# Retention, windowed attention and gated multi-branch mixing over normalised token features

A Trainium2 kernel in Tile, and a series of changes to it. Each change is traced through the code, then its result is given.

The kernel is a list of `Step` objects walked in order: matrix-product steps, two halves per weight unit, and modulation steps from `ada_chunk`. Weights stream on the sync queue into three `raw` slots, those of the product steps are split into a high and a low part (`wH`, `wL`), and `mm3` accumulates three tensor-engine products into a tile in one of eight PSUM slots. Most of the normalisation, rotary embedding, attention and gating runs in generators in `bgq`, advanced by `pump(s.rate)` at the end of every step and emptied by `drain()`. Large activations live in tags `c0` upward of pool `rg`, one slot each, so a region is reused only after its earlier tile's last access. The order in which the Python code emits writes and reads decides the dependencies and the order in which tiles of one tag take their slot.

## The inputs

The reference program's inputs, by name, type and shape:

~~~text
x: float32 [1, 256, 2048]
c: float32 [1, 2048]
ctx: float32 [1, 256, 2048]
c_ctx: float32 [2048]
norm_gain: float32 [2, 2048]
ada_w: float32 [2, 2048, 6144]
ada_b: float32 [2, 6144]
ret_w_in: float32 [1, 2048, 12288]
ret_decay_logit_fwd: float32 [1, 8]
ret_decay_logit_bwd: float32 [1, 8]
ret_norm_gain: float32 [1, 4096]
ret_w_out: float32 [1, 4096, 2048]
attn_w_in: float32 [1, 2048, 5120]
attn_q_gain: float32 [1, 128]
attn_k_gain: float32 [1, 128]
attn_sink: float32 [1, 16]
attn_w_out: float32 [1, 2048, 2048]
mem_2: float32 [1, 256, 2048]
norm_in_g_2: float32 [1, 2048]
norm_mem_g_2: float32 [2048]
w_in_2: float32 [1, 2048, 17408]
w_mem_kv_2: float32 [1, 2048, 2048]
w_proj_a_2: float32 [1, 1024, 2048]
w_proj_b_2: float32 [1, 512, 2048]
w_proj_m_2: float32 [1, 1024, 2048]
w_out_2: float32 [1, 2048, 2048]
norm_final_g_2: float32 [2048]
~~~

## The kernel

This version passes the check below. Parts that the changes do not touch are left out, as marked.

~~~python
from collections import deque
from contextlib import ExitStack
import numpy as np
import concourse.bass as bass
import concourse.tile as tile
from concourse import mybir
from concourse._compat import with_exitstack
F16 = mybir.dt.float16
F32 = mybir.dt.float32
F32R = mybir.dt.float32r
AF = mybir.ActivationFunctionType
ALU = mybir.AluOpType
AX = mybir.AxisListType
P = 128
D = 2048
NT = 256
KT = D // P
EPS = 1e-6
NEG = -1e30
C_ID = 0
C_RROPE = 128
C_AROPE = C_RROPE + 1024
C_SROPE = C_AROPE + 512
C_MWIN = C_SROPE + 512
C_MCAUS = C_MWIN + 512
C_MDIL = C_MCAUS + 512
C_END = C_MDIL + 3 * 512
# ... lines 28 to 57 left out
    def mask(ok):
        return np.where(ok, f(0), f(NEG)).astype(f).reshape(P, -1)
# ... lines 60 to 73 left out
class Step:
    def __init__(self, unit, half, fn):
        self.unit, self.half, self.fn = unit, half, fn
        self.pre, self.post = [], []
        self.rate = 1
        self.w = None
@with_exitstack
def kernel_body(ctx: ExitStack, tc: tile.TileContext, A: dict, out: bass.AP, tap=None, stop=None):
    nc = tc.nc
    V, S, PE, G, SY = nc.vector, nc.scalar, nc.tensor, nc.gpsimd, nc.sync
    cp = ctx.enter_context(tc.tile_pool(name="cp", bufs=1))
    rg = ctx.enter_context(tc.tile_pool(name="rg", bufs=1))
    tp = ctx.enter_context(tc.tile_pool(name="tp", bufs=1))
    wp = ctx.enter_context(tc.tile_pool(name="wp", bufs=3))
    ps_g = ctx.enter_context(tc.tile_pool(name="ps_g", bufs=8, space=bass.MemoryType.PSUM))
    dp = ctx.enter_context(tc.tile_pool(name="dp", bufs=1, space=bass.MemoryType.DRAM))
# ... lines 90 to 94 left out
    def reg(i, shape, dt=F32):
        return rg.tile([P] + list(shape), dt, tag=f"c{i}", name=nm(f"c{i}"))
    def et(shape=(512,), dt=F32):
        return tp.tile([P] + list(shape), dt, tag="e", name=nm("e"), bufs=4)
    def bt(shape=(512,), dt=F32):
        return tp.tile([P] + list(shape), dt, tag="b", name=nm("b"), bufs=5)
    def rrt(shape, dt=F32):
        return tp.tile([P] + list(shape), dt, tag="rr", name=nm("rr"))
    def iot_(shape, dt=F32):
        return tp.tile([P] + list(shape), dt, tag="io", name=nm("io"))
    def st(shape):
        return tp.tile([P] + list(shape), F32, tag="s", name=nm("s"), bufs=12)
    def pg(shape=(512,)):
        return ps_g.tile([P] + list(shape), F32, tag="g", name=nm("g"))
    def pa(shape=(512,)):
        return ps_g.tile([P] + list(shape), F32, tag="g", name=nm("a"))
    def const(shape, name, dt=F32):
        return cp.tile([P] + list(shape), dt, tag=name, name=name)
    def f32(ap):
        return ap.bitcast(F32)
# ... lines 115 to 117 left out
    def mm3(ps, a, b, start, stop):
        PE.matmul(ps, a[0], b[0], start=start, stop=False)
        PE.matmul(ps, a[0], b[1], start=False, stop=False)
        PE.matmul(ps, a[1], b[0], start=False, stop=stop)
    bgq = deque()
    steps = []
    def pump(n):
        while n and bgq:
            try:
                next(bgq[0])
                n -= 1
            except StopIteration:
                bgq.popleft()
    def drain():
        while bgq:
            pump(1)
    flags = set()
# ... lines 135 to 137 left out
    def ada_unit(W, r0, c0, fn):
        steps.append(Step(Unit([(0, 512, W[r0 : r0 + 512, c0 : c0 + 512])]), None, fn))
    def gemm(W, units, cols, mode, prov, done, nt=2, interleave=None, narrow=False):
        box = {}
        mine = []
        nm_ = 4 if mode == "B" else nt
        nk = 4 * len(units)
# ... lines 145 to 173 left out
        for u in units:
            un = Unit([(o, n, W[u * 512 : u * 512 + 512, c0 : c0 + n]) for o, (c0, n) in _offs(cols)])
            for half in range(2):
                s = Step(un, half, make(hs, u, half))
                steps.append(s)
                mine.append(s)
                hs += 1
            if interleave:
                interleave()
        return mine
    def _offs(cols):
        o, r = 0, []
# ... lines 186 to 192 left out
    def rows(t, r0, ap, n):
        S.dma_start(t[r0 : r0 + n, :], ap.rearrange("(r p) -> r p", p=P))
# ... lines 195 to 242 left out
    V.tensor_copy(vec1, tv[:, 32:128])
    def gen_vectors():
        tv2 = pa([P])
        PE.transpose(tv2[:, 0:98], v2[0:98, :], ident[0:98, 0:98])
        V.tensor_copy(vec2, tv2[:, 0:98])
        yield
        log_sigmoid()
        yield
# ... lines 251 to 267 left out
    def ada_chunk(l, c, after=None):
        box = {}
        W = A["ada_w"][l]
        def unit(u):
            def fn(raw):
                if u == 0:
                    box["ps"] = pa()
                for j in range(4):
                    PE.matmul(
                        box["ps"][32 * j : 32 * j + 32, :],
                        cT[:, 4 * u + j, :],
                        raw[:, j, :],
                        start=u == 0,
                        stop=u == 3,
                        tile_position=(0, 32 * j),
                    )
                if u == 3:
                    bgq.appendleft(fin())
            return fn
        def fin():
            e = et()
            S.copy(e, box["ps"])
            yield
            yield
            t = pa([4, 4, 32])
            for f in range(4):
                PE.transpose(t[:, f], e[:, f * P : f * P + P], ident)
            m = st([4, 2])
            V.tensor_reduce(m, t[:, :, :, 0:2].rearrange("p f j i -> p f i j"), axis=AX.X, op=ALU.add)
            which, f0 = c // 4, (c % 4) * 4
            b0 = l * 48 + c * 4
            dst = mods[l][which][:, f0 : f0 + 4, :]
            bias = adab[:, b0 : b0 + 4].unsqueeze(2).to_broadcast([P, 4, 2])
            if which == 1:
                gb = ngain[:, l * 16 + f0 : l * 16 + f0 + 4].unsqueeze(2).to_broadcast([P, 4, 2])
                V.tensor_tensor(m, m, bias, op=ALU.add)
                V.scalar_tensor_tensor(dst, m, 1.0, gb, op0=ALU.add, op1=ALU.mult)
            else:
                V.tensor_tensor(dst, m, bias, op=ALU.add)
            if after:
                after()
        return [lambda u=u: ada_unit(W, u * 512, c * 512, unit(u)) for u in range(4)]
    mkD = dp.tile([8, P, NT], F32, name="mkD")
    mvD = dp.tile([2, P, 1024], F32, name="mvD")
    xD = dp.tile([4, P, 4, 512], F32, name="xD")
    yD = dp.tile([8, P, 4, 512], F32, name="yD")
    x1D = dp.tile([2, P, 8, NT], F32, name="x1D")
# ... lines 315 to 335 left out
    for f2 in range(8):
# ... lines 337 to 341 left out
        for i in range(2):
            f = 2 * f2 + i
            H, L = mH[f // 8][:, f % 8], mL[f // 8][:, f % 8]
            S.activation(H, ps[:, i], AF.Copy, scale=memg[:, f : f + 1])
            V.scalar_tensor_tensor(L, ps[:, i], memg[:, f : f + 1], f32(H), op0=ALU.mult, op1=ALU.subtract)
    def gen_mem():
        q = const([2, 4], "mq")
        for t in range(2):
            row_sums(nat[t], q[:, t])
            yield
        row_rstd(rcm, q, 2)
        yield
        spread_rows(rbm, rcm, 2)
        yield
    xT = [reg(i, [4, 512]) for i in (8, 9, 10, 11)]
    def gen_x():
        q = const([4, 4], "xq")
        for t in range(4):
            row_sums(xn[t], q[:, t])
            yield
        r = st([4])
        row_rstd(r, q, 4)
        yield
        spread_rows(rb0, r, 4)
        yield
        for f in range(16):
            ps = pa()
            for t in range(4):
                PE.transpose(ps[:, t * P : t * P + P], xn[t][:, f * P : f * P + P], ident)
            if f % 2:
                S.copy(xT[f // 4][:, f % 4], ps)
            else:
                V.tensor_copy(xT[f // 4][:, f % 4], ps)
            if f % 4 == 3:
                G.dma_start(xD[f // 4], xT[f // 4])
            yield
# ... lines 378 to 393 left out
    def mem_k(c):
        def done(ps):
            for m in range(4):
                e = et([NT])
                V.tensor_tensor(e, ps[m], rbm, op=ALU.mult)
                G.dma_start(mkD[c * 4 + m], e)
        return dict(
            W=A["w_mem_kv_2"][0], cols=[(c * 512, 512)], mode="B",
            prov=lambda kt: [(mH[kt // 8][:, kt % 8], mL[kt // 8][:, kt % 8], 0, NT)], done=done, narrow=True,
        )
    def mem_v(c):
        def done(ps):
            for m in range(2):
                e = et()
                S.activation(e, ps[m], AF.Copy, scale=rcm[:, m : m + 1])
                G.dma_start(mvD[m][:, c * 512 : c * 512 + 512], e)
        return dict(
            W=A["w_mem_kv_2"][0], cols=[(1024 + c * 512, 512)], mode="A",
# ... lines 412 to 423 left out
    def xprov(kt):
        return [(xH[kt // 4][:, kt % 4], xL[kt // 4][:, kt % 4], 0, 512)]
# ... lines 426 to 430 left out
    R = {}
    def ret_qk_done(h):
        def done(ps):
            qkH = R["qkH"] = reg(8, [4, 512], F32R)
            qkL = R["qkL"] = reg(9, [4, 512], F32R)
            for m in range(4):
                e = et([2, NT])
                sw, raw = e[:, 0], e[:, 1]
                S.copy(sw[0:64], ps[m][64:128, 0:NT])
                S.copy(sw[64:128], ps[m][0:64, 0:NT])
                V.tensor_tensor(raw, ps[m][:, 0:NT], R["rope"][:, 0, m % 2], op=ALU.mult)
                V.tensor_tensor(sw, sw, R["rope"][:, 1, m % 2], op=ALU.mult)
                V.tensor_tensor(raw, raw, sw, op=ALU.add)
                S.copy(qkH[:, m, NT:512], ps[m][:, NT:512])
                V.tensor_sub(qkL[:, m, NT:512], ps[m][:, NT:512], f32(qkH[:, m, NT:512]))
                split(raw, qkH[:, m, 0:NT], qkL[:, m, 0:NT])
            bgq.append(ret_S(h))
        return done
    def ret_v_done(h):
        def done(ps):
            R["vH"] = reg(10, [4, 512], F32R)
            R["vL"] = reg(11, [4, 512], F32R)
            for m in range(4):
                split(ps[m], R["vH"][:, m], R["vL"][:, m])
            bgq.append(ret_PV(h))
        return done
    def ret_g_done(h):
        def done(ps):
            sg = R["sg"] = reg(12, [4, 512])
            for m in range(4):
                S.activation(sg[:, m], ps[m], AF.Silu)
            bgq.append(ret_Y(h))
        return done
    def ret_S(h):
        qkH, qkL = R["qkH"], R["qkL"]
        E = bt([384])
# ... lines 467 to 475 left out
        PH = R["PH"] = reg(14, [1536], F32R)
        PL = R["PL"] = reg(15, [1536], F32R)
# ... lines 478 to 495 left out
        for t in range(2):
            for d in range(2):
                mm3(
                    ps[:, t],
                    (qkH[:, 2 + d, t * P : t * P + P], qkL[:, 2 + d, t * P : t * P + P]),
                    (qkH[:, d, 0:NT], qkL[:, d, 0:NT]),
                    d == 0,
                    d == 1,
                )
        raw = bt()
        for t in range(2):
            u0 = P - P * t
            V.scalar_tensor_tensor(raw[:, t * NT : t * NT + NT], ps[:, t], 0.0625, E[:, u0 : u0 + NT], op0=ALU.mult, op1=ALU.mult)
        split(raw, PH[:, 1024:1536], PL[:, 1024:1536])
        yield
    def sum_bc(acc, n, w, r=None):
        aH, aL = bt([w], F32R), bt([w], F32R)
        split(acc, aH, aL)
        yield
        ps = pa([w])
        PE.matmul(ps, ones, aH, start=True, stop=False)
        PE.matmul(ps, ones, aL, start=False, stop=True)
        r = bt([w]) if r is None else r
        S.activation(r, ps, AF.Sqrt, scale=1.0 / n, bias=epsb)
        V.reciprocal(r, r)
        return r
    def ret_PV(h):
        vH, vL, PH, PL = R["vH"], R["vL"], R["PH"], R["PL"]
        o = R["o"] = reg(13, [4, 512])
        acc = None
        for j in range(4):
            ps = pa()
            for t in range(2):
                mm3(
                    ps,
                    (vH[:, 2 + t, j * P : j * P + P], vL[:, 2 + t, j * P : j * P + P]),
                    (PH[:, t * 512 : t * 512 + 512], PL[:, t * 512 : t * 512 + 512]),
                    t == 0,
                    False,
                )
            for t in range(2):
                c = 1024 + t * NT
                mm3(
                    ps[:, 0:NT],
                    (vH[:, t, j * P : j * P + P], vL[:, t, j * P : j * P + P]),
                    (PH[:, c : c + NT], PL[:, c : c + NT]),
                    False,
                    t == 1,
                )
            S.copy(o[:, j], ps)
            sq = bt()
            S.activation(sq, ps, AF.Square)
            if acc is None:
                acc = sq
            else:
                V.tensor_tensor(acc, acc, sq, op=ALU.add)
            yield
        R["r"] = yield from sum_bc(acc, 512, 512)
        yield
    def ret_Y(h):
        o, r, sg = R["o"], R["r"], R["sg"]
        for j in range(4):
            V.scalar_tensor_tensor(o[:, j], o[:, j], retg[:, h * 4 + j : h * 4 + j + 1], r, op0=ALU.mult, op1=ALU.mult)
            V.tensor_tensor(o[:, j], o[:, j], sg[:, j], op=ALU.mult)
            if j % 2:
                yield
        G.dma_start(yD[h], o)
        yield
    def at(step, fn):
        step.pre.append(fn)
    ada0 = [ada_chunk(0, c) for c in range(12)]
    ada1 = [ada_chunk(1, c) for c in range(12)]
    bgq.append(gen_mem())
    bgq.append(gen_vectors())
    def spread(queue):
        def f(n=1):
            for _ in range(n):
                if queue:
                    queue.popleft()()
        return f
    def queue_h(j):
        bgq.append(gen_h(j))
    def x_load(t):
        SY.dma_start(xn[t], A["x" if t < 2 else "ctx"][0, (t % 2) * P : (t % 2) * P + P, :])
    aq = deque(f for c in (4, 0, 5, 1, 6, 2, 7, 3) for f in ada0[c])
    sp = spread(aq)
    mine = []
    for kw in (mem_k(0), mem_k(1), mem_v(0), mem_v(1)):
        mine += gemm(units=range(4), interleave=sp, **kw)
    for t in range(4):
        at(mine[4 + 2 * t], lambda t=t: x_load(t))
    at(mine[13], lambda: bgq.append(gen_x()))
    at(mine[18], lambda: queue_h(0))
    steps[-1].post.append(lambda: queue_h(1))
    for s in steps:
        s.rate = 2
    part = {}
    def part_out(name, region):
        def done(ps):
            t = part[name] = reg(region, [4, 512])
            for m in range(4):
                S.copy(t[:, m], ps[m])
        return done
    def part_in(name, done):
        def f(ps):
            for m in range(4):
                V.tensor_tensor(ps[m], ps[m], part[name][:, m], op=ALU.add)
            done(ps)
        return f
    def qk_cols(h):
        return [(h * 256, 256), (2048 + h * 256, 256)]
    def v_cols(h):
        return [(4096 + h * 512, 512)]
    def g_cols(h):
        return [(8192 + h * 512, 512)]
    sp(4)
    s2 = len(steps)
    gemm(rW, range(0, 2), qk_cols(0), "B", xprov, part_out("qk", 13), interleave=lambda: sp(4))
    at(steps[s2], drain)
    steps[s2 + 5].post.append(lambda: queue_h(2))
    w2 = iter((3, 1))
    gemm(rW, range(0, 2), v_cols(0), "A", xprovA, part_out("v", 12), nt=4, interleave=lambda: sp(next(w2)))
    steps[-1].post.append(lambda: queue_h(3))
    s3 = len(steps)
    gemm(rW, range(2, 4), qk_cols(0), "B", xprov, part_in("qk", ret_qk_done(0)))
    at(steps[s3], lambda: drain_until("h2"))
    at(steps[s3 + 2], lambda: (drain_until("h3"), drain(), load_rrope()))
    gemm(rW, range(2, 4), v_cols(0), "A", xprovA, part_in("v", ret_v_done(0)), nt=4)
    adaq = deque(x for c in ada0[8:12] + ada1 for x in c)
    sp = spread(adaq)
    for h in range(8):
        if h:
            gemm(rW, range(4), qk_cols(h), "B", xprov, ret_qk_done(h), interleave=sp)
            gemm(rW, range(4), v_cols(h), "A", xprovA, ret_v_done(h), nt=4, interleave=sp)
        gemm(rW, range(4), g_cols(h), "B", xprov, ret_g_done(h), interleave=sp)
    oW = A["ret_w_out"][0]
    yH, yL = [None] * 4, [None] * 4
    X1 = {}
    ystage = deque()
    def yprov(kt):
        h = (kt // 4) % 4
        return [(yH[h][:, kt % 4], yL[h][:, kt % 4], 0, 512)]
    def y_load(kt):
        e = (rrt if (kt // 2) % 2 == 0 else iot_)([2, 512])
        G.dma_start(e, yD[kt // 4][:, kt % 4 : kt % 4 + 2])
        ystage.append(e)
    def y_split(kt):
        h, j = (kt // 4) % 4, kt % 4
        if j == 0:
            yH[h] = reg(h, [4, 512], F32R)
            yL[h] = reg(4 + h, [4, 512], F32R)
        split(ystage.popleft(), yH[h][:, j : j + 2], yL[h][:, j : j + 2])
    def y_prefetch(base, kt0):
        gem = [s for s in steps if s.half is not None]
        for i in range(8):
            kt = kt0 + 2 * i
            b = gem[gem.index(base) + i - 2]
            at(b, lambda kt=kt: y_split(kt))
            b = gem[gem.index(base) + i - 4]
            b.post.append(lambda kt=kt: y_load(kt))
    def x1_alloc():
        drain()
        X1["l"] = [reg(8, [8, NT]), reg(9, [8, NT])]
        X1["c"] = [reg(10, [8, NT]), reg(11, [8, NT])]
        for q in range(4):
            f0 = (q % 2) * 4
            G.dma_start(X1["l"][q // 2][:, f0 : f0 + 4], xD[q][:, :, 0:NT])
            G.dma_start(X1["c"][q // 2][:, f0 : f0 + 4], xD[q][:, :, NT:512])
    gt0 = mods[0][2]
    def out0_done(c, half):
        def done(ps):
            xs = {k: [X1[k][(c * 4 + m) // 8][:, (c * 4 + m) % 8] for m in range(4)] for k in "lc"}
            def add(i, k):
                for m in range(4):
                    f = c * 4 + m
                    V.scalar_tensor_tensor(
                        xs[k][m], ps[m][:, i * NT : i * NT + NT], gt0[:, f, i : i + 1], xs[k][m], op0=ALU.mult, op1=ALU.add
                    )
            def sums(i, k):
                if c == 0 and i == 0:
                    X1["acc"] = bt([2, NT])
                for m in range(4):
                    a = X1["acc"][:, i]
                    if c + m == 0:
                        S.activation(a, xs[k][m], AF.Square)
                    else:
                        sq = et([NT])
                        S.activation(sq, xs[k][m], AF.Square)
                        V.tensor_tensor(a, a, sq, op=ALU.add)
            add(0, "l")
            if half and c == 3:
                sqrt_table()
                sums(0, "l")
                g = h1_norm(0, "l")
                next(g)
                add(1, "c")
                for _ in g:
                    pass
                for kt in range(4):
                    h1_make(kt, 0, "l")
                sums(1, "c")
                for i in range(2):
                    G.dma_start(x1D[i], X1["l"][i])
                bgq.append(h1_norm(1, "c"))
            else:
                add(1, "c")
                if half:
                    sums(0, "l")
                    sums(1, "c")
# ... lines 705 to 708 left out
    for half in range(2):
        for c in range(4):
            mine = gemm(oW, range(4 * half, 4 * half + 4), [(c * 512, 512)], "B", yprov, out0_done(c, half), interleave=sp)
            if c == 0:
                y_prefetch(mine[0], 16 * half)
                if half == 0:
                    at(mine[6], x1_alloc)
    while adaq:
        adaq.popleft()()
    aW = A["attn_w_in"][0]
    h1 = {}
    SCALE = P ** -0.5
    def h1_norm(i, k):
        if i == 0:
            h1["r"] = bt([2, NT])
            h1["H"], h1["L"] = {}, {}
        o = 4 * i
        h1["H"][k] = [reg(o, [8, NT], F32R), reg(o + 1, [8, NT], F32R)]
        h1["L"][k] = [reg(o + 2, [8, NT], F32R), reg(o + 3, [8, NT], F32R)]
        yield from sum_bc(X1["acc"][:, i], D, NT, h1["r"][:, i])
        yield
    def h1_make(kt, i, k):
        sh, sc, _ = mods[1]
        h = et([NT])
        V.tensor_tensor(h, X1[k][kt // 8][:, kt % 8], h1["r"][:, i], op=ALU.mult)
        V.tensor_scalar(h, h, sc[:, kt, i : i + 1], sh[:, kt, i : i + 1], op0=ALU.mult, op1=ALU.add)
        split(h, h1["H"][k][kt // 8][:, kt % 8], h1["L"][k][kt // 8][:, kt % 8])
    def h1p(kt):
        return [
            (h1["H"][k][kt // 8][:, kt % 8], h1["L"][k][kt // 8][:, kt % 8], i * NT, NT) for i, k in enumerate("lc")
        ]
    def h1pl(kt):
        return h1p(kt)[:1]
    def h1pA(kt, m):
        k = "lc"[m // 2]
        s = slice((m % 2) * P, (m % 2) * P + P)
        return (h1["H"][k][kt // 8][:, kt % 8, s], h1["L"][k][kt // 8][:, kt % 8, s])
    T = {}
    def rope_sw(dst, src, w):
        for a in range(0, P, 2 * w):
            S.copy(dst[a : a + w], src[a + w : a + 2 * w])
            S.copy(dst[a + w : a + 2 * w], src[a : a + w])
    def at_k_done(ps):
        kr = T["kr"] = reg(9, [4, 512])
        for m in range(4):
            S.copy(kr[:, m], ps[m])
        bgq.append(at_k())
    def at_k():
        kr = T["kr"]
        kH = T["kH"] = reg(12, [4, 512], F32R)
        kL = T["kL"] = reg(13, [4, 512], F32R)
        for m in range(4):
            sq = bt()
            S.activation(sq, kr[:, m], AF.Square)
            r = yield from sum_bc(sq, P, 512)
            V.scalar_tensor_tensor(kr[:, m], kr[:, m], kgain, r, op0=ALU.mult, op1=ALU.mult)
            yield
            e = et([2, NT])
            rope_sw(e[:, 0], kr[:, m, 0:NT], 32)
            k = kr[:, m, 0:NT]
            V.tensor_tensor(e[:, 0], e[:, 0], T["rope"][:, 1], op=ALU.mult)
            V.tensor_tensor(k, k, T["rope"][:, 0], op=ALU.mult)
            V.tensor_tensor(k, k, e[:, 0], op=ALU.add)
            split(kr[:, m], kH[:, m], kL[:, m])
            yield
    def at_v_done(ps):
        T["vH"] = reg(14, [4, 512], F32R)
        T["vL"] = reg(15, [4, 512], F32R)
        for m in range(4):
            split(ps[m], T["vH"][:, m], T["vL"][:, m])
        bgq.append(at_core(0))
    def at_q_done(g):
        def done(ps):
            drain()
            if g == 0:
                rm = rrt([2, 2, NT])
                T["rope"], T["mask"] = rm[:, 0], rm[:, 1]
                G.dma_start(T["rope"].rearrange("p a b -> p (a b)"), A["consts"][:, C_AROPE : C_AROPE + 512])
                G.dma_start(T["mask"].rearrange("p a b -> p (a b)"), A["consts"][:, C_MWIN : C_MWIN + 512])
            T["go"] = reg(8, [2, 4, NT])
            qr = T["qr"] = reg(10, [2, 4, NT])
            for m in range(4):
                S.activation(qr[:, 0, m], ps[m][:, 0:NT], AF.Copy, scale=qgain)
                S.activation(qr[:, 1, m], ps[m][:, 0:NT], AF.Square)
            if g:
                bgq.append(at_prep(g))
                bgq.append(at_core(g))
        return done
    def at_prep(g):
        qr = T["qr"]
        sq = reg(11, [2, 4, NT], F32R)
        for i in range(2):
            s = slice(2 * i, 2 * i + 2)
            split(qr[:, 1, s], sq[:, 0, s], sq[:, 1, s])
        yield
        yield
        ps = pa([NT])
        for h in range(4):
            for i in range(2):
                PE.matmul(ps[0:32], sel[:, 32 - h : 64 - h], sq[:, i, h], start=h + i == 0, stop=h + i == 4)
        e = et([NT])
        S.copy(e[0:32], ps[0:32])
        sw = [et([2, NT]), et([2, NT])]
        for i in range(2):
            s = slice(2 * i, 2 * i + 2)
            rope_sw(sw[i], qr[:, 0, s], 32)
        yield
        ps = pa([2, 32])
        for t in range(2):
            PE.transpose(ps[:, t], e[0:32, t * P : t * P + P], ident[0:32, 0:32])
        rq = st([2, 4])
        S.activation(rq, ps[:, :, 0:4], AF.Sqrt, scale=1.0 / P, bias=epsb)
        V.reciprocal(rq, rq)
        V.tensor_scalar(rq, rq, SCALE, None, op0=ALU.mult)
        yield
        qHL = reg(11, [2, 4, NT], F32R)
        for h in range(4):
            w = sw[h // 2][:, h % 2]
            q = qr[:, 0, h]
            G.tensor_tensor(w, w, T["rope"][:, 1], op=ALU.mult)
            G.tensor_tensor(q, q, T["rope"][:, 0], op=ALU.mult)
            G.tensor_tensor(q, q, w, op=ALU.add)
            if h % 2:
                s = slice(h - 1, h + 1)
                split(qr[:, 0, s], qHL[:, 0, s], qHL[:, 1, s])
        yield
        T["q"], T["rq"] = qHL, rq
        yield
    def at_core(g):
        qHL, rq = T["q"], T["rq"]
        yield from attend(
            4,
            lambda h: [(qHL[:, 0, h], qHL[:, 1, h])],
            lambda h: [(T["kH"][:, g], T["kL"][:, g])],
            lambda h, t: (T["vH"][:, t, g * P : g * P + P], T["vL"][:, t, g * P : g * P + P]),
            512, 1,
            lambda h, i: rq[:, i, h : h + 1],
            T["mask"],
            lambda h: g * 4 + h,
            lambda h, j: T["go"][:, 1, h],
            9,
        )
    def attend(nh, qf, kf, vf, nk, nd, scale, mask, sink, of, ptreg):
        sm, mxs, pts = {}, {}, {}
        nkt = nk // P
        if nk == NT:
            ptb = reg(ptreg, [2, 2, nkt, NT], F32R)
            pt2 = [ptb[:, 0], ptb[:, 1]]
        else:
            pt2 = [reg(ptreg, [2, nkt, NT], F32R), reg(ptreg + 1, [2, nkt, NT], F32R)]
        def scores(h):
            mx = st([2])
            qs, ks = qf(h), kf(h)
            if nk == NT:
                sb, pb = bt([2, NT]), pa([2, NT])
                s, pss = [sb[:, 0], sb[:, 1]], [pb[:, 0], pb[:, 1]]
            else:
                s, pss = [bt(), bt()], [pa(), pa()]
# ... lines 867 to 887 left out
        def softmax(h):
            s, nmx = sm[h], mxs.pop(h)
            sm_, rc = st([2]), st([2])
            for i in range(2):
                S.activation(s[i], s[i], AF.Exp, bias=nmx[:, i : i + 1], accum_out=sm_[:, i : i + 1])
            if sink is not None:
                es = st([2])
                S.activation(es, nmx, AF.Exp, bias=sinkb[:, sink(h) : sink(h) + 1])
                V.tensor_tensor(sm_, sm_, es, op=ALU.add)
            V.reciprocal(rc, sm_)
            for i in range(2):
                V.tensor_scalar(s[i], s[i], rc[:, i : i + 1], None, op0=ALU.mult)
        def transposes(h):
            s = sm.pop(h)
            t = pt2[h % 2]
            for k0 in range(0, nkt, 2):
                ps = pa([2, NT])
                for kk in range(2):
                    for i in range(2):
                        PE.transpose(ps[:, kk, i * P : i * P + P], s[i][:, (k0 + kk) * P : (k0 + kk) * P + P], ident)
                split(ps, t[:, 0, k0 : k0 + 2], t[:, 1, k0 : k0 + 2])
            pts[h] = t
        def values(h):
            t = pts.pop(h)
            ps = pa([2, NT])
            for j in range(nd):
                for k in range(nkt):
                    v = vf(h, k) if nd == 1 else vf(h, k, j)
                    mm3(ps[:, j], v, (t[:, 0, k], t[:, 1, k]), k == 0, k == nkt - 1)
            for j in range(nd):
                S.copy(of(h, j), ps[:, j])
        for i in range(nh + 4):
            if i >= 4:
                values(i - 4)
            if 2 <= i < nh + 2:
                transposes(i - 2)
            if 1 <= i <= nh:
                softmax(i - 1)
            if i < nh:
                scores(i)
            yield
    Y1 = {}
    def at_g_done(g):
        def done(ps):
            for m in range(4):
                S.activation(T["go"][:, 0, m], ps[m][:, 0:NT], AF.Silu)
            bgq.append(at_y(g))
        return done
    def at_y(g):
        if g == 0:
            Y1["H"] = [reg(4, [8, NT], F32R), reg(5, [8, NT], F32R)]
            Y1["L"] = [reg(6, [8, NT], F32R), reg(7, [8, NT], F32R)]
        o = T["go"][:, 1]
        for i in range(2):
            s = slice(2 * i, 2 * i + 2)
            V.tensor_tensor(o[:, s], o[:, s], T["go"][:, 0, s], op=ALU.mult)
            f = g * 4 + 2 * i
            split(o[:, s], Y1["H"][f // 8][:, f % 8 : f % 8 + 2], Y1["L"][f // 8][:, f % 8 : f % 8 + 2])
            yield
    def at_g(g):
        gemm(aW, range(4), [(3072 + g * 512, 512)], "B", h1pl, at_g_done(g), narrow=True)
    def at_q(g):
        return gemm(aW, range(4), [(g * 512, 512)], "B", h1pl, at_q_done(g), narrow=True)
    mine = at_q(0)
    mine += gemm(aW, range(4), [(2048, 512)], "B", h1p, at_k_done)
    for i in range(6):
        for q in range(2):
            at(mine[i], lambda kt=4 + 2 * i + q: h1_make(kt, 0, "l"))
    at(mine[3], drain)
    for i in range(8):
        for q in range(2):
            at(mine[3 + i], lambda kt=2 * i + q: h1_make(kt, 1, "c"))
    mine[10].post.append(lambda: bgq.append(at_prep(0)))
    gemm(aW, range(4), [(2560, 512)], "A", h1pA, at_v_done, nt=4)
    at_g(0)
    for g in range(1, 4):
        at_q(g)
        at_g(g)
    X2 = {}
    def y1p(kt):
        return [(Y1["H"][kt // 8][:, kt % 8], Y1["L"][kt // 8][:, kt % 8], 0, NT)]
    gt1 = mods[1][2]
    def out1_done(c):
        def done(ps):
            if c == 0:
                drain()
                X2["T"] = [reg(12, [8, NT]), reg(13, [8, NT])]
                for i in range(2):
                    G.dma_start(X2["T"][i], x1D[i])
                X2["H"] = [reg(0, [8, NT], F32R), reg(1, [8, NT], F32R)]
                X2["L"] = [reg(2, [8, NT], F32R), reg(3, [8, NT], F32R)]
            for m in range(4):
                f = c * 4 + m
                x = X2["T"][f // 8][:, f % 8]
                V.scalar_tensor_tensor(x, ps[m][:, 0:NT], gt1[:, f, 0:1], x, op0=ALU.mult, op1=ALU.add)
                H, L = X2["H"][f // 8][:, f % 8], X2["L"][f // 8][:, f % 8]
                S.activation(H, x, AF.Copy, scale=ing[:, f : f + 1])
                V.scalar_tensor_tensor(L, x, ing[:, f : f + 1], f32(H), op0=ALU.mult, op1=ALU.subtract)
            for m in range(4):
                f = c * 4 + m
                x = X2["T"][f // 8][:, f % 8]
                sq = et([NT]) if f else bt([NT])
                S.activation(sq, x, AF.Square)
                if f == 0:
                    X2["acc"] = sq
                else:
                    V.tensor_tensor(X2["acc"], X2["acc"], sq, op=ALU.add)
            if c == 3:
                bgq.append(x2_norm())
        return done
    def x2_norm():
        rb = X2["rb"] = cp.tile([P, NT], F32, tag="cT", name="rb2")
        r = yield from sum_bc(X2["acc"], D, NT)
        V.tensor_copy(rb, r)
        rm = rrt([2, 2, NT])
        X2["rope"], X2["mask"] = rm[:, 0], rm[:, 1]
        G.dma_start(X2["rope"].rearrange("p a b -> p (a b)"), A["consts"][:, C_SROPE : C_SROPE + 512])
        for i in range(2):
            V.tensor_tensor(X2["rope"][:, i], X2["rope"][:, i], rb, op=ALU.mult)
        yield
        X2["n"] = [reg(4, [4, 512]), reg(5, [4, 512])]
        q = st([2, 4])
        for t in range(2):
            for k in range(4):
                ps = pa([4, P])
                for i in range(4):
                    f = 4 * k + i
                    PE.transpose(ps[:, i], X2["T"][f // 8][:, f % 8, t * P : t * P + P], ident)
                S.copy(X2["n"][t][:, k], ps)
                j = bt()
                S.activation(j, ps, AF.Square, accum_out=q[:, t, k : k + 1])
                yield
        r = st([2])
        V.tensor_reduce(r, q, axis=AX.X, op=ALU.add)
        S.activation(r, r, AF.Sqrt, scale=1.0 / D, bias=epsb)
        X2["rc"] = const([2], "rc2")
        V.reciprocal(X2["rc"], r)
        yield
    pW = A["attn_w_out"][0]
    for c in range(4):
        mine = gemm(pW, range(4), [(c * 512, 512)], "B", y1p, out1_done(c), narrow=True)
        if c == 0:
            at(mine[6], drain)
    bW = A["w_in_2"][0]
    def h2p(kt):
        return [(X2["H"][kt // 8][:, kt % 8], X2["L"][kt // 8][:, kt % 8], 0, NT)]
# ... lines 1034 to 1036 left out
    B = {}
    def rope_done(name, region):
        def done(ps):
            if name == "q":
                drain()
            t = B[name] = reg(region, [2, 4, NT], F32R)
            bgq.appendleft(rope_evac(ps, t))
        return done
    def rope_evac(ps, t):
# ... lines 1046 to 1058 left out
    def v2_done(name, region, then=None):
        def done(ps):
            t = B[name] = reg(region, [2, 2, 512], F32R)
            for m in range(2):
                H, L = t[:, 0, m], t[:, 1, m]
                rc = X2["rc"][:, m : m + 1]
                S.activation(H, ps[m], AF.Copy, scale=rc)
                V.scalar_tensor_tensor(L, ps[m], rc, f32(H), op0=ALU.mult, op1=ALU.subtract)
            if then:
                then()
        return done
    def gate_done(func, name, then=None):
        def done(ps):
            if func == AF.Sigmoid:
                drain()
            t = B[name] = iot_([4, NT])
            for m in range(4):
                V.tensor_tensor(t[:, m], ps[m][:, 0:NT], X2["rb"], op=ALU.mult)
            for m in range(0, 4, 2):
                S.activation(t[:, m : m + 2], t[:, m : m + 2], func)
            if then:
                then()
# ... lines 1081 to 1091 left out
    DS, DV = [None] * 3, [None] * 3
# ... lines 1093 to 1102 left out
    def dil_core():
# ... lines 1104 to 1122 left out
        def transposes(h):
            PH, PL = pts[h] = reg(9, [6, NT], F32R), reg(12, [6, NT], F32R)
# ... lines 1125 to 1130 left out
        def values(h):
            PH, PL = pts.pop(h)
# ... lines 1133 to 1155 left out
    for g in range(3):
        gemm(bW, range(4), [(4096 + g * 512, 512)], "B", h2p, rope_done("q", 11), narrow=True)
        gemm(bW, range(4), [(5632 + g * 512, 512)], "B", h2p, rope_done("k", 12), narrow=True)
        steps[-1].post.append(lambda g=g: bgq.append(dil_scores(g)))
        def setv(g=g):
            DV[g] = B[f"v{g}"]
        gemm(bW, range(4), [(7168 + g * 512, 512)], "A", h2pA, v2_done(f"v{g}", 13 + g, setv))
    steps[-1].post.append(lambda: bgq.append(dil_core()))
    gemm(bW, range(4), [(8704, 512)], "B", h2p, gate_done(AF.Silu, "zb", lambda: bgq.append(dil_fin())), narrow=True)
    def qm_done(c):
        def done(ps):
            drain()
            t = B["q"] = reg(11, [2, 4, NT], F32R)
            for m in range(4):
                e = et([NT])
                V.tensor_tensor(e, ps[m][:, 0:NT], X2["rb"], op=ALU.mult)
                split(e, t[:, 0, m], t[:, 1, m])
            bgq.append(mem_core(c))
        return done
    def mem_core(c):
# ... lines 1176 to 1208 left out
    for c in range(2):
        gemm(bW, range(4), [(9216 + c * 512, 512)], "B", h2p, qm_done(c), narrow=True)
        gemm(bW, range(4), [(10240 + c * 512, 512)], "B", h2p, gate_done(AF.Silu, "z", lambda c=c: bgq.append(mem_fin(c))), narrow=True)
    def moba_core(c):
        q, k, v = B["q"], B["k"], B["v"]
# ... lines 1214 to 1235 left out
    for c in range(2):
        gemm(bW, range(4), [(c * 512, 512)], "B", h2p, rope_done("q", 11), narrow=True)
        gemm(bW, range(4), [(1024 + c * 512, 512)], "B", h2p, rope_done("k", 12), narrow=True)
        gemm(bW, range(4), [(2048 + c * 512, 512)], "A", h2pA, v2_done("v", 13, lambda c=c: bgq.append(moba_core(c))))
        gemm(bW, range(4), [(3072 + c * 512, 512)], "B", h2p, gate_done(AF.Silu, "z", lambda c=c: bgq.append(moba_fin(c))), narrow=True)
    M = {}
    def yap(kt):
        return [(B["yaH"][:, kt], B["yaL"][:, kt], 0, NT)]
    def ybp(kt):
        return [(B["yb"][:, 0, kt], B["yb"][:, 1, kt], 0, NT)]
    def ymp(kt):
        return [(B["ymH"][:, kt], B["ymL"][:, kt], 0, NT)]
    def proj_done(c, i):
        def done(ps):
            g = B["gate"]
            if i == 0:
                M["acc"] = reg(11, [4, NT])
            acc = M["acc"]
            if i == 2 and c == 0:
                M["H"] = [reg(12, [8, NT], F32R), reg(13, [8, NT], F32R)]
                M["L"] = [reg(14, [8, NT], F32R), reg(15, [8, NT], F32R)]
            for m in range(4):
                if i == 0:
                    V.tensor_tensor(acc[:, m], ps[m][:, 0:NT], g[:, m], op=ALU.mult)
                else:
                    V.tensor_tensor(g[:, m], ps[m][:, 0:NT], g[:, m], op=ALU.mult)
                    V.tensor_tensor(acc[:, m], acc[:, m], g[:, m], op=ALU.add)
                if i == 2:
                    f = c * 4 + m
                    split(acc[:, m], M["H"][f // 8][:, f % 8], M["L"][f // 8][:, f % 8])
        return done
    for c in range(4):
        for i, (o, W, n, pr) in enumerate(
            ((15360, A["w_proj_m_2"][0], 2, ymp), (13312, A["w_proj_b_2"][0], 1, ybp), (11264, A["w_proj_a_2"][0], 2, yap))
        ):
            gemm(bW, range(4), [(o + c * 512, 512)], "B", h2p, gate_done(AF.Sigmoid, "gate"), narrow=True)
            gemm(W, range(n), [(c * 512, 512)], "B", pr, proj_done(c, i), narrow=True)
            if c == 0 and i == 0:
                steps[-2 * n].pre.append(lambda: drain())
    fW = A["w_out_2"][0]
    def mp(kt, m):
# ... lines 1277 to 1279 left out
        def done(ps):
            if c == 0:
                M["g"] = reg(0, [4, 512])
                G.dma_start(M["g"].rearrange("p a b -> p (a b)"), A["norm_final_g_2"].unsqueeze(0).to_broadcast([P, D]))
                M["q"] = const([2, 4], "fq")
            for m in range(2):
                x = X2["n"][m][:, c]
                V.tensor_tensor(x, ps[m], x, op=ALU.add)
                j = et()
                S.activation(j, x, AF.Square, accum_out=M["q"][:, m, c : c + 1])
                V.tensor_tensor(x, x, M["g"][:, c], op=ALU.mult)
            if c == 3:
                r, r2 = st([2]), st([2])
                V.tensor_reduce(r, M["q"], axis=AX.X, op=ALU.add)
                S.activation(r, r, AF.Sqrt, scale=1.0 / D, bias=epsb)
                V.reciprocal(r2, r)
                for m in range(2):
                    for k in range(4):
                        x = X2["n"][m][:, k]
                        if k % 2:
                            S.activation(x, x, AF.Copy, scale=r2[:, m : m + 1])
                        else:
                            V.tensor_scalar(x, x, r2[:, m : m + 1], None, op0=ALU.mult)
                        SY.dma_start(out[0, m * P : m * P + P, k * 512 : k * 512 + 512], x)
# ... lines 1304 to 1306 left out
    units = []
    for s in steps:
        if not units or units[-1] is not s.unit:
            units.append(s.unit)
    upos = {id(u): i for i, u in enumerate(units)}
    loaded = [0]
    def load_to(n):
        while loaded[0] < min(n, len(units)):
            u = units[loaded[0]]
            u.raw = wp.tile([P, 4, 512], F32, tag="raw", name=nm("raw"))
            for o, n_, ap in u.pieces:
                SY.dma_start(u.raw[:, :, o : o + n_], ap.rearrange("(k p) c -> p k c", p=P))
            loaded[0] += 1
    products = [s for s in steps if s.half is not None]
    state = [0, 0]
    def split_to(n, last):
        while state[0] < min(n, len(products)):
# ... lines 1324 to 1327 left out
            H = wp.tile([P, 2, 512], F32R, tag="wH", name=nm("wH"))
            L = wp.tile([P, 2, 512], F32R, tag="wL", name=nm("wL"))
            split(s.unit.raw[:, 2 * s.half : 2 * s.half + 2], H, L)
            s.w = (H, L)
            state[0] += 1
    for i, s in enumerate(steps):
        if stop is not None and i >= stop:
            break
# ... lines 1336 to 1346 left out
        load_to(u + 4)
        for f in s.post:
            f()
        pump(s.rate)
    drain()
    if tap:
        tap(locals())
_INS = [
# ... lines 1355 to 1359 left out
_OUTS = [((1, 256, 2048), 'float32')]
def kernel(**inputs):
# ... lines 1362 to 1368 left out
    def add(name, a):
        arrays[f"in_{name}_dram"] = a
        args[name] = nc.dram_tensor(f"in_{name}_dram", a.shape, _mybir.dt.from_np(a.dtype), kind="ExternalInput").ap()
# ... lines 1372 to 1377 left out
    out = nc.dram_tensor("out_0_dram", shape, _mybir.dt.from_np(_np.dtype(dtype)), kind="ExternalOutput").ap()
# ... lines 1379 to 1383 left out
~~~

## The check

Each version is built for the chip and then run in the instruction-level simulator with its race detector on. The run must end, and the outputs must be finite and agree with the reference within bounds. A version can fail by a data race (a PSUM bank conflict among them), a semaphore race, a deadlock, NaN or inf, wrong values, a read of memory that it has not written, or a refusal by the build. The simulator fills memory that was never written with NaN and refuses most reads of bytes that still belong to an earlier tile. Tile gives a tile its slot at its first write; tiles of one tag take their slots in the order in which the code first writes them, while other ready work may be reordered; a deadlock over slots is found when the kernel is built.

## Change 1, to the kernel above

~~~diff
--- before.py
+++ after.py
@@ -565,8 +565,8 @@
         step.pre.append(fn)
     ada0 = [ada_chunk(0, c) for c in range(12)]
     ada1 = [ada_chunk(1, c) for c in range(12)]
+    bgq.append(gen_vectors())
     bgq.append(gen_mem())
-    bgq.append(gen_vectors())
     def spread(queue):
         def f(n=1):
             for _ in range(n):
@@ -587,8 +587,6 @@
     at(mine[13], lambda: bgq.append(gen_x()))
     at(mine[18], lambda: queue_h(0))
     steps[-1].post.append(lambda: queue_h(1))
-    for s in steps:
-        s.rate = 2
     part = {}
     def part_out(name, region):
         def done(ps):
~~~

The change queues `gen_vectors` ahead of `gen_mem` in `bgq` and removes the loop that sets `rate` to 2 on the steps built so far. Two things are to be checked: whether `gen_mem` has written `rbm` and `rcm` before the `done` functions of `mem_k` and `mem_v` read them, and whether `gen_x` and `gen_h` read `xn` and `xT` before other tiles take those slots.

`mem_k(0)` runs in `mine[0]` to `mine[7]`, and its `done` reads `rbm` in `mine[7]`. Before that come seven products and three ada steps, so ten calls of `pump(1)`. `gen_mem` needs four advances: two `row_sums`, `row_rstd` into `rcm`, `spread_rows` into `rbm`. Six are left for `gen_vectors`, whose printed body yields twice. Both tiles are therefore written ahead of their first reader in code order, and `mem_v` reads `rcm` later still.

`x_load` fills `xn` before `mine[4]` to `mine[10]`, and `gen_x` is queued before `mine[13]`. Each `gen_h` is appended behind it, so the slower rate leaves their mutual order alone. `at(steps[s2], drain)` finishes `gen_x` before any `part_out` writes `reg(13)` or `reg(12)`. `xT` holds regions 8 to 11; `ret_qk_done(0)` takes 8 and 9 in `steps[s3 + 3]`, and `ret_v_done(0)` takes 10 and 11 later. The `drain()` at `steps[s3 + 2]` precedes both, so every queued read of `xT` comes before reuse; those of `xn` are in `gen_x`, ahead of `gen_h(2)` and `gen_h(3)`, which take its regions.

Verdict: it passes the check.

Result: the version passed the check.

## Change 2, to the kernel above

~~~diff
--- before.py
+++ after.py
@@ -565,6 +565,9 @@
         step.pre.append(fn)
     ada0 = [ada_chunk(0, c) for c in range(12)]
     ada1 = [ada_chunk(1, c) for c in range(12)]
+    def run_now(lst):
+        for f in lst:
+            f()
     bgq.append(gen_mem())
     bgq.append(gen_vectors())
     def spread(queue):
@@ -586,7 +589,7 @@
         at(mine[4 + 2 * t], lambda t=t: x_load(t))
     at(mine[13], lambda: bgq.append(gen_x()))
     at(mine[18], lambda: queue_h(0))
-    steps[-1].post.append(lambda: queue_h(1))
+    at(mine[31], lambda: queue_h(1))
     for s in steps:
         s.rate = 2
     part = {}
@@ -790,8 +793,8 @@
             for m in range(4):
                 S.activation(qr[:, 0, m], ps[m][:, 0:NT], AF.Copy, scale=qgain)
                 S.activation(qr[:, 1, m], ps[m][:, 0:NT], AF.Square)
+            bgq.append(at_prep(g))
             if g:
-                bgq.append(at_prep(g))
                 bgq.append(at_core(g))
         return done
     def at_prep(g):
@@ -957,7 +960,6 @@
     for i in range(8):
         for q in range(2):
             at(mine[3 + i], lambda kt=2 * i + q: h1_make(kt, 1, "c"))
-    mine[10].post.append(lambda: bgq.append(at_prep(0)))
     gemm(aW, range(4), [(2560, 512)], "A", h1pA, at_v_done, nt=4)
     at_g(0)
     for g in range(1, 4):
~~~

The change adds an uncalled `run_now`, queues `gen_h(1)` before `mine[31]`, and queues `at_prep(0)` from `at_q_done(0)` instead of after `mine[10]`. Two things are to be checked: whether `gen_h(1)` reads its `mods[0]` columns only after `fin` has written them, and whether every `h1_make` read of `X1["c"]` precedes the first write by `at_prep(0)` to a tile of tag `c11`.

The sixteenth `sp()` places unit 3 of chunk 1 behind `mine[31]`, and only that step calls `bgq.appendleft(fin())` for `mods[0][0][:, 4:8]`. `gen_h(1)`, queued before `mine[31]`, gets ahead of that `fin` and reads unwritten columns. This fault shows only when the program runs; the second place stops the build earlier.

`at_q_done(0)` drains and then queues `at_prep(0)` in `mine[7]`, the eighth step of `at_q(0)`. `pump(1)` after `mine[7]` emits the split into `sq = reg(11, ...)`; after `mine[9]` it emits the matmuls on `sq` and `S.copy(e[0:32], ps[0:32])`. `h1_make` for kt 14 and 15 stands at `mine[10]` and reads `X1["c"][1]`, the earlier `c11` tile.

`c11` has one slot, so `sq` waits for those reads. They write `h`, a tile of tag `e` that must follow `at_prep`'s `e`. That `e` needs `ps`, and `ps` needs `sq`. The circle is closed; the key product lacks kt 14 and 15, and weight loads pile up behind the three `raw` slots.

Verdict: it deadlocks.

Result: the version deadlocked.

~~~text
DeadlockException: Deadlock detected!
Tile raw_1608_12243 (needed by I-12244, InstDMACopy from kernel.py::1320) is waiting for a slot of tag 'raw' of pool 'wp' (bufs=3); all of that tag's slots are held by raw_1567_11884, raw_1578_11972, raw_1595_12096.
Tile c11_1586_12025 (needed by I-12026, InstTensorCopy from kernel.py::116) is waiting for a slot of tag 'c11' of pool 'rg' (bufs=1); all of that tag's slots are held by c11_1300_9705.
If the tiles on a line above must be live at the same time, raise bufs= for their tag or give some of them another tag.
  line 1381, in kernel: with _tile.TileContext(nc) as tc:
~~~

## Change 3, to the kernel above

~~~diff
--- before.py
+++ after.py
@@ -790,8 +790,8 @@
             for m in range(4):
                 S.activation(qr[:, 0, m], ps[m][:, 0:NT], AF.Copy, scale=qgain)
                 S.activation(qr[:, 1, m], ps[m][:, 0:NT], AF.Square)
+            bgq.append(at_prep(g))
             if g:
-                bgq.append(at_prep(g))
                 bgq.append(at_core(g))
         return done
     def at_prep(g):
~~~

The change makes `at_q_done` queue `at_prep(g)` for every `g`, while the existing `mine[10].post` entry that queues `at_prep(0)` stays. Two things are to be checked: whether `qr[:, 0]` is rotated exactly once before the split whose `qHL` `at_core(0)` uses, and whether every `h1_make` read of `X1["c"]` precedes the first write by `at_prep(0)` to a tile of tag `c11`.

`at_prep` rotates in place: `G.tensor_tensor(q, q, T["rope"][:, 0], op=ALU.mult)`, then adds `w` into `q`, a view of `qr[:, 0, h]`. `at_prep(0)` is now queued in `mine[7]` and again by `mine[10].post`. `pump` finishes the head of `bgq` first, so the second run rotates rotated values and replaces `T["q"]` before `at_core(0)`, queued by `at_v_done`, reads it. That gives wrong values at run time, but the second place fails earlier, in the build.

`X1["c"][1]` is the old tile of `c11`, a tag with one slot. `h1_make` reads its kt 10 to 15 in `mine[8]`, `mine[9]` and `mine[10]`. The early `at_prep(0)` advances once per step: `sq = reg(11, ...)` is split after `mine[7]`, and `S.copy(e[0:32], ps[0:32])` comes after `mine[9]`.

So `sq` waits for the kt 14 and 15 reads. Their `h` tiles share tag `e` and must be first written after that `e`, which waits for `ps`, whose matmuls read `sq`. Nothing in the ring can move, and the three `raw` slots fill behind the stalled key product.

Verdict: it deadlocks.

Result: the version deadlocked.

~~~text
DeadlockException: Deadlock detected!
Tile raw_1608_12243 (needed by I-12244, InstDMACopy from kernel.py::1318) is waiting for a slot of tag 'raw' of pool 'wp' (bufs=3); all of that tag's slots are held by raw_1567_11884, raw_1578_11972, raw_1595_12096.
Tile c11_1586_12025 (needed by I-12026, InstTensorCopy from kernel.py::116) is waiting for a slot of tag 'c11' of pool 'rg' (bufs=1); all of that tag's slots are held by c11_1300_9705.
If the tiles on a line above must be live at the same time, raise bufs= for their tag or give some of them another tag.
  line 1379, in kernel: with _tile.TileContext(nc) as tc:
~~~
